# A change to a kernel

A Trainium2 kernel in raw Bass. Each change is traced through the code before it is run; then its result is given, and at the end why.

## The inputs

From the reference program:

~~~python
D_MODEL = 1024
BATCH = 1
SEQ = 256
DEPTH = 2
HEAD_DIM = 64
N_HEADS_A = 4
N_HEADS_B = 4
N_HEADS_C = 4
N_HEADS_D = 4
N_KV_D = 2
DIFF_DIM = HEAD_DIM // 2
IDX_HEADS = 8
IDX_DIM = 64
TOPK_MAX = 256
WINDOW = 128
BLOCK = 128
D_FF = 4 * D_MODEL
D_PLE = 256
ROPE_THETA = 10000.0
EPS = 1e-6
NEG_INF = -1e30
MIX_WIDTH = (N_HEADS_A + N_HEADS_B + N_HEADS_C + N_HEADS_D) * HEAD_DIM
SPLIT_WIDTHS = (
    N_HEADS_A * HEAD_DIM, N_HEADS_A * HEAD_DIM, N_HEADS_A * HEAD_DIM,
    IDX_HEADS * IDX_DIM, IDX_DIM, IDX_HEADS,
    N_HEADS_B * HEAD_DIM, N_HEADS_B * HEAD_DIM, N_HEADS_B * HEAD_DIM,
    N_HEADS_B,
    N_HEADS_C * HEAD_DIM, N_HEADS_C * HEAD_DIM, N_HEADS_C * HEAD_DIM,
    N_HEADS_D * HEAD_DIM, N_KV_D * HEAD_DIM, N_KV_D * HEAD_DIM,
)
D_IN = sum(SPLIT_WIDTHS)
ATTN_GROUPS = ((128, 1), (512, 4), (2048, 16))
N_GROUPS = len(ATTN_GROUPS)
HEADS_PER_GROUP = 6
N_ATTN_HEADS = N_GROUPS * HEADS_PER_GROUP
ATTN_WIDTH = N_ATTN_HEADS * HEAD_DIM
def setup_inputs(seed=0):
    out = dict(first_inputs(seed))
    for name, value in second_inputs(seed + 1).items():
        if name != "x":
            out[name + "_2"] = value
    return out
def setup_inputs(seed=0):
    import zlib
    import numpy as np
    out = dict(_drawn_inputs(seed))
    spreads = {}
    factors = {'lambda_q2': 5.467,
     'diff_subln': 2.851,
     'norm_pre_mlp': 2.765,
     'norm_post_mlp': 2.983,
     'rel_bias_2': 8.0,
     'b_in_2': 8.0,
     'sinks': 4.735}
    for name, (base, spread) in spreads.items():
        noise = np.random.default_rng([zlib.crc32(name.encode()), seed]).standard_normal(out[name].shape)
        drawn = base * np.exp(spread * noise) if base else spread * noise
        out[name] = __import__('jax').numpy.asarray(drawn.astype(out[name].dtype))
    for name, factor in factors.items():
        out[name] = (out[name] * factor).astype(out[name].dtype)
    return out
~~~

## The kernel

This version passes the check below. Parts that the changes do not touch are left out, as marked.

~~~python
import math
from contextlib import ExitStack
import numpy as np
import concourse.bass as bass
from concourse import mybir
F32 = mybir.dt.float32
F32R = mybir.dt.float32r
BF16 = mybir.dt.bfloat16
I32 = mybir.dt.int32
ALU = mybir.AluOpType
ACT = mybir.ActivationFunctionType
AX = mybir.AxisListType
P = 128
DM = 1024
S = 256
TILES = S // P
DEPTH = 2
KB = DM // P
# ... lines 19 to 23 left out
HD = 64
# ... lines 25 to 31 left out
B_Q, B_K, B_V, B_F = 1352, 1608, 1864, 2120
C_Q, C_K, C_V = 2124, 2380, 2636
D_Q, D_K, D_V = 2892, 3148, 3276
D_IN = 3404
# ... lines 36 to 42 left out
HG = 6
GROUPS = ((128, 1), (512, 4), (2048, 16))
# ... lines 45 to 54 left out
T_QK, T_JOB, T_MIX, T_N2, T_P, T_MLP, T_PX, TS1 = 4, 11, 30, 34, 38, 40, 56, 60
# ... lines 56 to 62 left out
SCALE = {"A": HD ** -0.5, "B": HD ** -0.5, "C": (HD // 2) ** -0.5, "D": HD ** -0.5, "E": HD ** -0.5}
# ... lines 64 to 76 left out
class Tally:
    def __init__(self, sem, per, credit=0, step=1):
        self.sem, self.per, self.credit, self.step = sem, per, credit, step
    def at(self, blk, layer, k):
        base = self.credit + (DEPTH * self.per[0] if blk else 0)
        return layer * (self.per[blk] * self.step) + (k + base) * self.step
def constants():
    i = np.arange(P)
    c = {}
    ident = np.eye(P, dtype=np.float32)
# ... lines 87 to 110 left out
    onehot = (np.arange(32)[:, None] == bucket[None]).astype(np.float32) * np.float32(HD ** 0.5)
    ok = np.concatenate([np.tile((dist >= 0) & (d <= w) & (d % s == 0), (HG, 1)) for w, s in GROUPS])
# ... lines 113 to 117 left out
def program(nc, a, out):
    bias_rows = nc.dram_tensor("bias_rows", (18, P, 512), F32, kind="Internal").ap()
    with ExitStack() as ctx:
        def sb(name, shape, dt=F32):
            return ctx.enter_context(nc.sbuf_tensor(name, shape, dt))
        def psum(name, shape):
            return ctx.enter_context(nc.psum_tensor(name, shape, F32))
        def sem(name):
            return ctx.enter_context(nc.semaphore(name))
# ... lines 127 to 129 left out
        X = sb("X", [P, TILES, DM])
# ... lines 131 to 137 left out
        arena = sb("arena", [P, 17100])
        def room(lo, *dims):
            n = int(np.prod(dims))
            ap = arena[:, lo:lo + n]
            if len(dims) == 1:
                return ap
            names = "abcd"[:len(dims)]
            kw = {names[i]: dims[i] for i in range(1, len(dims))}
            return ap.rearrange(f"p ({' '.join(names)}) -> p {' '.join(names)}", **kw)
        Z = room(0, TILES, D_IN)
# ... lines 148 to 183 left out
        ident = sb("ident", [P, P])
        identb = sb("identb", [P, P], BF16)
        maskb = sb("maskb", [P, 2, P], BF16)
        amask = sb("amask", [P, TILES, S], BF16)
        decay = sb("decay", [P, RH, 2, P])
        rowsb = decay[0:18].rearrange("p a b c -> p (a b c)")[:, 0:512]
        rowsb_of = lambda g: decay[HG * g:HG * g + HG].rearrange("p a b c -> p (a b c)")[:, 0:512]
        rot = sb("rot", [P, 2, TILES, P])
        cosd = sb("cosd", [P, TILES, 96])
        sind = sb("sind", [P, TILES, 96])
        freq = sb("freq", [P, 96])
        posi = sb("posi", [P, TILES], I32)
        posf = sb("posf", [P, TILES])
        small = sb("small", [P, 424])
# ... lines 198 to 206 stand in the diff
        IW = sb("IW", [P, TILES, IDX_HEADS])
        SCO = sb("SCO", [P, S])
        m8 = sb("m8", [P, 8])
        LF = sb("LF", [P, 5, TILES, 4])
        bns = sb("bns", [P, 4, 6])
        bna = sb("bna", [P, 4, 2])
        G = psum("G", [P, 4, 512])
        T = psum("T", [P, 2, 512])
        A = psum("A", [P, 2, 512])
        s_raw = [Tally(sem(f"s_raw{n}"), (UNITS1 // RAW, UNITS2 // RAW + more), step=16)
                 for n, more in enumerate((1, 1, FJ - 1, FJ - 1))]
# ... lines 218 to 221 left out
        s_evac = Tally(sem("s_evac"), (CH1, 29), credit=2)
# ... lines 223 to 225 left out
        s_x = Tally(sem("s_x"), (3, 2), credit=1)
        s_xh = Tally(sem("s_xh"), (3, 2), credit=1)
        s_ng = Tally(sem("s_ng"), (8, 0))
        s_sq = Tally(sem("s_sq"), (8, 0))
        s_ss = Tally(sem("s_ss"), (2, 0))
# ... lines 231 to 237 stand in the diff
        s_lg = Tally(sem("s_lg"), (2, 0))
        s_dot = Tally(sem("s_dot"), (3, 0))
# ... lines 240 to 252 left out
        s_pp = Tally(sem("s_pp"), (2, 0), credit=2)
# ... lines 254 to 261 left out
        s_yr = Tally(sem("s_yr"), (0, RH))
        s_sz = Tally(sem("s_sz"), (0, 8))
# ... lines 264 to 270 stand in the diff
        s_rot0 = sem("s_rot0")
        s_tab = sem("s_tab")
        s_ang = sem("s_ang")
        s_sin = sem("s_sin")
        s_bmm = sem("s_bmm")
        s_bvec = sem("s_bvec")
        s_brow = sem("s_brow")
        s_dec = sem("s_dec")
        s_seen = sem("s_seen")
        s_tile = sem("s_tile")
# ... lines 281 to 287 stand in the diff
                sp.wait_ge(s_lo.sem, s_lo.at(blk, L, u - RAW + 1))
                dst = raw[:, slot, 0:kb * cols].rearrange("p (k n) -> p k n", n=cols)
                return sp.dma_start(dst, src).then_inc(s_raw[slot].sem, 16)
# ... lines 291 to 308 stand in the diff
                    for c in range(2):
                        for k in range(2):
# ... lines 311 to 319 left out
                for n, name in enumerate(("norm_post_mix", "norm_post_mlp")):
                    sp.dma_start(gains[:, n:n + 1, :], a[name][bass.ds(L, 1), :].partition_broadcast(P)).then_inc(
                        s_gain.sem, 16)
                sp.dma_start(PB[:], a["p"][bass.ds(L, 1)].rearrange("l b (m p) d -> p (l b m) d", p=P)).then_inc(
# ... lines 324 to 342 left out
            sp.wait_ge(s_mix.sem, s_mix.at(0, DEPTH, 0))
            with sp.Fori(0, DEPTH) as L:
# ... lines 345 to 368 left out
                for n, name in enumerate(("ln1_g_2", "ln1_b_2")):
                    sp.dma_start(gains[:, n:n + 1, :], a[name][bass.ds(L, 1), :].partition_broadcast(P)).then_inc(
# ... lines 371 to 399 left out
                sp.wait_ge(s_x.sem, s_x.at(1, L, 1))
                for n, name in enumerate(("ln2_g_2", "ln2_b_2")):
                    sp.dma_start(gains[:, n:n + 1, :], a[name][bass.ds(L, 1), :].partition_broadcast(P)).then_inc(
                        s_gain.sem, 16)
            for m, done in enumerate((s_xh, s_x)):
                sp.wait_ge(done.sem, done.at(1, DEPTH, 0))
                sp.dma_start(out.rearrange("b (m p) d -> p (b m) d", p=P)[:, m], X[:, m]).then_inc(s_out, 16)
# ... lines 407 to 451 left out
        def _(pe):
# ... lines 453 to 507 left out
            def turn_ahead(blk, L, t, n):
                pe.wait_ge(s_xh.sem, s_xh.at(blk, L, n))
                row_turn(blk, L, t, 0)
            def first_chunk(blk, L, c, t, x, group=0):
                for m in range(TILES):
                    for k in range(2):
                        if (m, k) == (0, 1):
                            pe.wait_ge(s_x.sem, s_x.at(blk, L, x))
# ... lines 516 to 554 left out
            def pair_turn(L, q, kt):
                m = JOBS2[q][1]
                pe.wait_ge(s_exp.sem, s_exp.at(1, L, q + 1))
                pe.wait_ge(s_o.sem, s_o.at(1, L, q))
# ... lines 559 to 569 stand in the diff
                rows = slice(m * P, (m + 1) * P)
                if kind == "A":
# ... lines 572 to 575 left out
                if kind == "B":
                    pe.wait_ge(s_const3, 48)
                    pe.wait_ge(s_lf.sem, s_lf.at(0, L, 3))
                pe.wait_ge(s_exp.sem, s_exp.at(0, L, q - 1))
                for u in range(4):
                    if kind == "C":
                        qb, kb = 13 + u // 2, 15 + u // 2
                        part = slice(32 * (2 * x + u % 2), 32 * (2 * x + u % 2) + 32)
                    else:
                        qb, kb = {"A": (5 + u // 2, 7 + u // 2), "B": (9 + u // 2, 11 + u // 2),
                                  "D": (17 + u // 2, 19 + u // 2)}[kind]
                        part = slice(HD * (u % 2), HD * (u % 2) + HD)
# ... lines 588 to 603 left out
            def logits2(L, q):
# ... lines 605 to 607 left out
                for g in range(3):
                    for h in range(2):
                        part = slice(HD * h, HD * (h + 1))
# ... lines 611 to 614 left out
            def run_jobs(blk, L, jobs, t0, logits, probs, beside=None):
                for q in range(len(jobs) + 2):
# ... lines 617 to 622 left out
                    if 1 <= q <= len(jobs):
# ... lines 624 to 630 stand in the diff
                    pe.wait_ge(s_evac.sem, s_evac.at(0, L, c - 1))
                    chunk(0, L, 0, 2 * c, c % 2)
                zb = lambda col: [Z[:, m, col:col + P] for m in range(TILES)]
# ... lines 634 to 637 left out
                def dots(m, heads, n_dot):
                    n = (m + 1) * P
                    for h in heads:
                        part = slice(HD * (h % 2), HD * (h % 2) + HD)
# ... lines 642 to 694 left out
                pe.wait_ge(s_tfree.sem, s_tfree.at(0, L, T_N2))
# ... lines 696 to 716 left out
                pe.wait_ge(s_pp.sem, s_pp.at(0, L, 1))
# ... lines 718 to 721 left out
                pe.wait_ge(s_pp.sem, s_pp.at(0, L, 2))
                last_pair(0, L, [(U_PLE1 + 3 + k, XH, XL, UK * k, UK, bank_pair(0), k == 0, k == 1) for k in range(2)],
                          lambda: turn_ahead(0, L, TS1, 3))
            with pe.Fori(0, DEPTH) as L:
# ... lines 726 to 769 left out
                def outputs(h):
# ... lines 771 to 773 left out
                    nc.tensor.matmul(A[:, 1], SCT[:, h, S:S + P], v(1), start=False, stop=True).then_inc(s_ro.sem, 1)
# ... lines 775 to 846 left out
        def _(act):
            def act_(out_, in_, func, **kw):
                return nc.scalar.activation(out_, in_, func, **kw)
            def hi(blk, L, i, c):
# ... lines 851 to 853 left out
                act_(whi[:, c % PARTS, 0:n], raw[:, slot, 0:n], ACT.Copy).then_inc(s_hi.sem, 1)
# ... lines 855 to 869 left out
            def row_hi(blk, L, t, m, gain=None):
                for b in range(2):
                    tt = t + 2 * m + b
                    act.wait_ge(s_t.sem, s_t.at(blk, L, tt + 1))
                    src = T[:, tt % 2, :].rearrange("p (k s) -> p k s", s=P)
                    dst = XH[:, UK * b:UK * b + UK, m * P:(m + 1) * P]
                    if gain is None:
                        ins = act_(dst, src, ACT.Copy)
                    else:
                        for k in range(UK):
                            ins = act_(dst[:, k, :], src[:, k, :], ACT.Copy, scale=gain[:, UK * b + k:UK * b + k + 1])
                    ins.then_inc(s_thi.sem, 1)
# ... lines 882 to 888 left out
            def root(blk, L, k, norm, n, m=0):
                act.wait_ge(s_ms.sem, s_ms.at(blk, L, k))
                act_(stat[:, 1, norm, m:m + n], stat[:, 0, norm, m:m + n], ACT.Sqrt).then_inc(s_sd.sem, 1)
            def exps(blk, L, q, jobs, probs):
# ... lines 893 to 897 left out
                for u in range(4):
                    ins = act_(probs[:, q % 2, u, 0:n], logit(q, u)[:, 0:n], ACT.Exp, bias=nm[:, q, u:u + 1],
                               scale=SCALE[kind], accum_out=ls[:, q, u:u + 1])
                ins.then_inc(s_exp.sem, 1)
            def pair_exps(L, q):
                m = JOBS2[q][1]
                act.wait_ge(s_nm.sem, s_nm.at(1, L, q + 1))
                for h in range(2):
                    ins = act_(PR2[m][:, h], PR2[m][:, h], ACT.Exp, bias=nm[:, q, h:h + 1], scale=SCALE["E"],
                               accum_out=ls[:, q, h:h + 1])
                ins.then_inc(s_exp.sem, 1)
            def pair_copies(L, q):
                m = JOBS2[q][1]
                for kt in range(m + 1):
                    for h in range(2):
# ... lines 913 to 941 stand in the diff
                    ins = act_(room(12288, TILES, DM)[:, m], X[:, m, :], ACT.Square, accum_out=stat[:, 0, 0, m:m + 1])
                ins.then_inc(s_ss.sem, 1)
                root(0, L, 1, 0, 2)
                def project(i, c, cols=COLS):
                    act.wait_ge(s_used.sem, s_used.at(0, L, 4 * i + 2 * c + 2))
                    for m in range(TILES):
                        dst = Z[:, m, c * COLS:c * COLS + cols] if isinstance(i, int) else \
                            Z[:, m, bass.ds(i * 1024 + c * COLS, cols)]
                        src = pair(2 if c == CH1 - 1 else c % 2)[:, m, 0:cols]
                        ins = act_(dst, src, ACT.Copy, scale=stat[:, 2, 0, m:m + 1])
                    ins.then_inc(s_evac.sem, 1)
                act.wait_ge(s_rs.sem, s_rs.at(0, L, 1))
# ... lines 954 to 959 stand in the diff
                    act.wait_ge(s_rlf.sem, s_rlf.at(0, L, m))
                    dst = RL[:, heads[0]:heads[0] + len(heads), 0:n].rearrange("p (j b) s -> p b j s", b=2)
                    act_(dst, A[:, :, 0:nj * n].rearrange("p b (j s) -> p b j s", s=n), ACT.Relu).then_inc(s_rl.sem, 1)
# ... lines 963 to 972 left out
                act_(LF[:, 1], LF[:, 1], ACT.Exp).then_inc(s_lg.sem, 1)
# ... lines 974 to 976 left out
                act_(LF[:, 2], LF[:, 2], ACT.Ln).then_inc(s_lg.sem, 1)
# ... lines 978 to 993 left out
                turn_hi(0, L, 0, T_MIX + 2, UK, XH[:, UK:KB])
                def square(k, m, n, bank):
                    act_(room(8192, 2, TILES, COLS)[:, n, m], pair(bank)[:, m, :], ACT.Square,
# ... lines 997 to 999 left out
                square(2, 0, 0, 1)
# ... lines 1001 to 1013 stand in the diff
                ins.then_inc(s_ss.sem, 1)
                root(0, L, 5, 3, 2)
                act.wait_ge(s_rs.sem, s_rs.at(0, L, 2))
                def inner(i, j, used, bank=0):
                    act.wait_ge(s_used.sem, s_used.at(0, L, 4 * i + used))
                    for m in range(TILES):
                        ins = act_(H[:, m, :], pair(bank)[:, m, :], ACT.Relu, scale=stat[:, 2, 3, m:m + 1])
# ... lines 1021 to 1037 left out
                act_(PP[:, :, 0:COLS], pair(0), ACT.Copy).then_inc(s_pp.sem, 1)
# ... lines 1039 to 1050 left out
                act_(PP[:, :, COLS:DM], pair(0), ACT.Copy).then_inc(s_pp.sem, 1)
                hi(0, L, 0, U_PLE1 + 2)
                row_hi(0, L, T_PX, 1)
                his(0, L, 0, U_PLE1 + 3, U_PLE1 + 4)
                def sigmoid(n, m):
                    act_(SG[:, m], pair(1 - n)[:, m], ACT.Sigmoid).then_inc(s_sg.sem, 1)
                act.wait_ge(s_sgf.sem, s_sgf.at(0, L, 0))
                act.wait_ge(s_used.sem, s_used.at(0, L, U_PLE1 + 3))
                sigmoid(0, 0)
                sigmoid(0, 1)
# ... lines 1061 to 1070 stand in the diff
                hi(*nxt, 0, 1)
                row_hi(*nxt, 0, 1, gain)
            for L in range(DEPTH):
# ... lines 1074 to 1093 left out
                def gate(c, func, dst, src):
                    act.wait_ge(s_evac.sem, s_evac.at(1, L, c + 1))
                    act_(dst, src, func).then_inc(s_sz.sem, 1)
# ... lines 1097 to 1123 left out
                def inner2(i, j, used, bank=0):
                    act.wait_ge(s_used.sem, s_used.at(1, L, 4 * i + used))
                    act_(H2, pair(bank)[:, :, 0:256], ACT.Silu).then_inc(s_act.sem, 1)
# ... lines 1127 to 1141 left out
                if L + 1 < DEPTH:
                    hi(1, L + 1, 0, 0)
                    row_hi(1, L + 1, 0, 0)
                    hi(1, L + 1, 0, 1)
                root(1, L, 8, 3, 1, 1)
                if L + 1 < DEPTH:
                    row_hi(1, L + 1, 0, 1)
# ... lines 1149 to 1157 stand in the diff
            half = 16
            while half:
                for n in range(2):
                    v = lamv[:, n * 128:n * 128 + 64].rearrange("p (l d) -> p l d", d=32)
                    dst = v[:, :, 0:half] if half > 1 else lsum[:, 2 * n:2 * n + 2].unsqueeze(2)
                    ins = tt(dst, v[:, :, 0:half], v[:, :, half:2 * half], ALU.add)
                if half > 1:
# ... lines 1165 to 1179 stand in the diff
            pool.drain()
# ... lines 1181 to 1197 stand in the diff
                rope(pool, nc.gpsimd, RTP, A_K, 4, HD, 0).then_inc(s_prope.sem, 1)
                pool.drain()
# ... lines 1200 to 1206 left out
                rope(pool, nc.gpsimd, RTP, D_K, 2, HD, 0)
# ... lines 1208 to 1213 left out
            pool.wait_ge(s_bvec, 1)
            for g in range(3):
                pool.dma_start(bias_rows[g::3], rowsb_of(g).unsqueeze(1).to_broadcast([HG, P, 512])).then_inc(s_brow, 16)
            pool.wait_ge(s_brow, 48)
            pool.dma_start(decay[:], a["c_decay"]).then_inc(s_dec, 16)
            for L in range(DEPTH):
                def bias_tiles(j, free):
                    pool.wait_ge(*free)
                    pool.sem_inc(s_tile, 1)
# ... lines 1223 to 1228 left out
        def _(dve):
            tt, ts, stt = nc.vector.tensor_tensor, nc.vector.tensor_scalar, nc.vector.scalar_tensor_tensor
            def lo(blk, L, i, c):
                n, slot = size(blk, c), c % RAW
                dve.wait_ge(s_hi.sem, s_hi.at(blk, L, 4 * i + c + 1))
                tt(wlo[:, c % PARTS, 0:n], raw[:, slot, 0:n], whi[:, c % PARTS, 0:n].bitcast(F32),
                   ALU.subtract).then_inc(s_lo.sem, 1)
            def los(blk, L, i, *cs):
                for c in cs:
                    lo(blk, L, i, c)
# ... lines 1239 to 1258 left out
            def row_lo(blk, L, t, m, b, gain=None):
                tt_ = t + 2 * m + b
                dve.wait_ge(s_thi.sem, s_thi.at(blk, L, split_no(blk, tt_) + 1))
                src = T[:, tt_ % 2, :].rearrange("p (k s) -> p k s", s=P)
                hx, lx = (x[:, UK * b:UK * b + UK, m * P:(m + 1) * P] for x in (XH, XL))
                if gain is None:
                    ins = tt(lx, src, hx.bitcast(F32), ALU.subtract)
                else:
                    for k in range(UK):
                        ins = stt(out=lx[:, k, :], in0=src[:, k, :], scalar=gain[:, UK * b + k:UK * b + k + 1],
                                  in1=hx[:, k, :].bitcast(F32), op0=ALU.mult, op1=ALU.subtract)
                ins.then_inc(s_tfree.sem, 1)
            def row_los(blk, L, t, m, gain=None):
                for b in range(2):
                    row_lo(blk, L, t, m, b, gain)
            def mean(norm, n, width):
                return ts(stat[:, 0, norm, 0:n], stat[:, 0, norm, 0:n], 1.0 / width, EPS, ALU.mult, ALU.add)
            def row_mean(norm, m):
# ... lines 1277 to 1279 left out
                ts(st, st, 1.0 / DM, EPS, ALU.mult, ALU.add).then_inc(s_ms.sem, 1)
# ... lines 1281 to 1283 left out
            def prep(blk, L, q, jobs):
                kind, m, _ = jobs[q]
                n = (m + 1) * P
                dve.wait_ge(s_log.sem, s_log.at(blk, L, q + 1))
                g = G[:, 2 * (q % 2):2 * (q % 2) + 2, :].rearrange("p b (h s) -> p h b s", s=S)
# ... lines 1289 to 1300 stand in the diff
                if m == 0:
                    dve.wait_ge(s_br[j % 2].sem, s_br[j % 2].at(1, L, j // 2 + 1))
                dve.wait_ge(s_log.sem, s_log.at(1, L, q + 1))
                dve.sem_inc(s_seen, 1)
                for h in range(2):
                    bias = BR[j % 2][:, 3 * h:3 * h + 3, P * (1 - m):S].bitcast(F32)
                    nc.vector.tensor_tensor_reduce(PR2[m][:, h], logit_set(q, h), bias, 1.0, 2 * NEG, ALU.add, ALU.max,
                                                   mx[:, q, h:h + 1])
                dve.drain()
                ts(nm[:, q, 0:2], mx[:, q, 0:2], -SCALE["E"], None, ALU.mult).then_inc(s_nm.sem, 1)
            def pair_outputs(L, q):
# ... lines 1312 to 1315 left out
                tt(YA[:, m, 2 * j * HD:2 * (j + 1) * HD].rearrange("p (h d) -> p h d", h=2),
                   heads_out(q).rearrange("p (h d) -> p h d", h=2),
                   rl[:, q, 0:2].unsqueeze(2).to_broadcast([P, 2, HD]), ALU.mult).then_inc(s_o.sem, 1)
            def copy_turned(blk, L, q, jobs, t0, dst):
                kind, m, _ = jobs[q]
                w = 4 * P
                for kt in range(m + 1):
                    t = t0 + job_banks(jobs, q) + kt
                    dve.wait_ge(s_t.sem, s_t.at(blk, L, t + 1))
                    nc.vector.tensor_copy(dst[:, q % 2, kt, 0:w], T[:, t % 2, 0:w]).then_inc(s_tfree.sem, 1)
            def outputs(blk, L, q, jobs):
                kind, m, x = jobs[q]
                dve.wait_ge(s_pv.sem, s_pv.at(blk, L, q + 1))
                if kind == "D":
                    tt(ls[:, q, :], ls[:, q, :], es[:, q, :], ALU.add)
# ... lines 1331 to 1333 left out
                src = A[:, q % 2, 0:4 * HD].rearrange("p (u d) -> p u d", d=HD)
                by = rl[:, q, :].unsqueeze(2).to_broadcast([P, 4, HD])
                if kind != "C":
                    dst = Z[:, m, MIX0 + MIXCOL[kind]:MIX0 + MIXCOL[kind] + 4 * HD].rearrange("p (u d) -> p u d", d=HD)
# ... lines 1338 to 1344 stand in the diff
                dve.drain()
                two = CB.rearrange("p (h m d) -> p h m d", m=2, d=HD)
                tt(CO[:, m, :, :].rearrange("p (h x) d -> p h x d", x=2)[:, :, x, :], two[:, :, 0, :], two[:, :, 1, :], ALU.add).then_inc(s_o.sem, 1)
            def run_jobs(blk, L, jobs, t0, dst, beside=None):
                for q in range(len(jobs) + 2):
# ... lines 1350 to 1354 left out
                        outputs(blk, L, q - 2, jobs)
                    if beside:
# ... lines 1357 to 1392 stand in the diff
                tt(NG[:, m, cols], pair(bank)[:, m, :], gains[:, row, cols], ALU.mult).then_inc(s_ng.sem, 1)
            def add_normed(norm, m):
                dve.drain()
                for c in range(2):
                    xc = X[:, m, c * COLS:(c + 1) * COLS]
# ... lines 1398 to 1411 stand in the diff
                rope(dve, nc.vector, RT, A_IQ, 9, HD, 0)
                ts(IW[:], Z[:, :, A_IW:A_IW + IDX_HEADS], IDX_HEADS ** -0.5 * HD ** -0.5, None, ALU.mult)
                dve.drain()
                for r in range(2):
                    ins = nc.vector.tensor_copy(DUP[:, :, r * HD:(r + 1) * HD], Z[:, :, A_IK:A_IK + HD])
                ins.then_inc(s_rope.sem, 1)
                los(0, L, 0, 8, 9, 10)
# ... lines 1419 to 1437 left out
                def mask(m):
# ... lines 1439 to 1441 left out
                    ts(sc, sc, TAKEN / 2, NEG, ALU.is_gt, ALU.mult)
                    dve.drain()
# ... lines 1444 to 1452 stand in the diff
                        ts(LF[:, 3], LF[:, 0], 0.0, None, ALU.min)
                        return
                    dve.wait_ge(s_lg.sem, s_lg.at(0, L, step))
                    if step == 1:
                        ts(LF[:, 2], LF[:, 1], 1.0, None, ALU.add).then_inc(s_lf.sem, 1)
                        return
                    tt(LF[:, 3], LF[:, 3], LF[:, 2], ALU.subtract)
                    dve.drain()
                    ts(LF[:, 4], LF[:, 3], -1.0 / SCALE["B"], None, ALU.mult).then_inc(s_lf.sem, 1)
# ... lines 1462 to 1472 left out
                def beside(q):
                    if q == 0:
                        lo(0, L, 0, 13)
                    elif q == 3:
                        dve.wait_ge(s_evac.sem, s_evac.at(0, L, CH1))
                        rope(dve, nc.vector, RT, D_Q, 4, HD, 0).then_inc(s_rope.sem, 1)
# ... lines 1479 to 1489 left out
                nc.vector.tensor_reduce(stat[:, 0, 1, :], CS.rearrange("p m h d -> p (m h) d"), AX.X, ALU.add)
                dve.drain()
                mean(1, 8, HD).then_inc(s_ms.sem, 1)
# ... lines 1493 to 1495 left out
                tt(co, co, stat[:, 2, 1, :].unsqueeze(2).to_broadcast([P, 8, HD]), ALU.mult)
                dve.drain()
# ... lines 1498 to 1504 stand in the diff
                lo(0, L, 0, U_OUT + 3)
# ... lines 1506 to 1508 left out
                row_mean(2, 0)
# ... lines 1510 to 1525 stand in the diff
                dve.drain()
                def inner(i, j, bank=0):
                    dve.wait_ge(s_act.sem, s_act.at(0, L, i + j + 1))
                    for m in range(TILES):
                        ins = stt(out=H[:, m, :], in0=pair(bank)[:, m, :], scalar=stat[:, 2, 3, m:m + 1], in1=H[:, m, :],
# ... lines 1531 to 1561 left out
                row_los(0, L, T_PX, 1)
                los(0, L, 0, U_PLE1 + 3, U_PLE1 + 4)
                def gated_add(n, m):
# ... lines 1565 to 1570 left out
                    return tt(X[:, m, cols], X[:, m, cols], TMP[:, m], ALU.add)
# ... lines 1572 to 1578 stand in the diff
                row_lo(*nxt, 0, 0, 1, gain)
                gated_add(1, 1).then_inc(s_x.sem, 1)
                lo(*nxt, 0, 1)
                row_los(*nxt, 0, 1, gain)
            for L in range(DEPTH):
                def project(i, c, dst, cols=COLS):
# ... lines 1585 to 1587 left out
                    tt(dst, pair(bank)[:, :, 0:cols], BIN[:, c % 2, 0:cols].unsqueeze(1).to_broadcast([P, TILES, cols]),
                       ALU.add).then_inc(s_evac.sem, 1)
# ... lines 1590 to 1598 left out
                tt(ZV[:, :, 0:256], pair(0)[:, :, 256:512], half[:, :, 256:512], ALU.add).then_inc(s_evac.sem, 1)
# ... lines 1600 to 1633 left out
                def decayed(h):
                    dve.wait_ge(s_sc.sem, s_sc.at(1, L, h + 1))
                    tt(SCT[:, h, 0:S], A[:, h % 2, 0:S], decay[:, h].rearrange("p a b -> p (a b)"), ALU.mult)
                    tt(SCT[:, h, S:S + P], A[:, h % 2, S:S + P], decay[:, h, 0], ALU.mult).then_inc(s_sd2.sem, 1)
# ... lines 1638 to 1646 left out
                def normalise(h):
# ... lines 1648 to 1655 left out
                    ts(stat[:, 0, h % 2, 0:2], b[:, :, 1], LN_EPS, None, ALU.add).then_inc(s_ms.sem, 1)
# ... lines 1657 to 1690 left out
                for n in range(2):
# ... lines 1692 to 1695 left out
                    tt(mc, mc, TMP2, ALU.add).then_inc(s_m.sem, 1)
# ... lines 1697 to 1709 left out
                def row_spread(norm, m):
# ... lines 1711 to 1713 left out
                    ts(stat[:, 0, norm, m:m + 1], bna[:, m, 1:2], LN_EPS, None, ALU.add).then_inc(s_ms.sem, 1)
                def row_norm(k, norm, m):
# ... lines 1716 to 1724 left out
                    ins.then_inc((s_xh, s_x)[m].sem, 1)
# ... lines 1726 to 1789 left out
~~~

## The check

Each version is built for the chip and then run in the instruction-level simulator with its race detector on. The run must end, and the outputs must be finite and agree with the reference within bounds. A version can fail by a data race, a semaphore race, a deadlock, NaN or inf, wrong values, a read of memory that it has not written, or a refusal by the build. The simulator fills memory that was never written with NaN and refuses most reads of bytes that still belong to an earlier tile. The race detector takes semaphore waits and drains, with what follows from them, as order. Queue order serves between TensorE's matmuls and transposes, except in the row-tile case below; on another engine it does not order a compute instruction's write after an earlier compute instruction's read, whatever the distance. It also counts as data races, when nothing orders them, two engines on one PSUM bank and 32-partition quadrant, reads included; two matmuls from different row tiles of one tiling mode into one bank and quadrant; and two Pool instructions in which different Q7 cores both read or both write the same 16 partitions, the cores being counted from each operand's start partition. A wait on an engine's compute instruction covers its earlier compute instructions. Most reads of SBUF or PSUM bytes last written under another tensor's name are refused, padding included.

## Change 1, to the kernel above

~~~diff
--- before.py
+++ after.py
@@ -198,9 +198,8 @@
         bforget, sink = small[:, 0:8], small[:, 8:16]
         subln, lamv, lamc = small[:, 16:144], small[:, 144:400], small[:, 400:404]
         lsum, lam = small[:, 404:408], small[:, 408:410]
-        cur = sb("cur", [P, 90])
+        sink8 = sb("sink8", [P, 8])
         pre = sb("pre", [P, 2, DEPTH, KB])
-        prec = sb("prec", [P, 2, KB])
         stat = sb("stat", [P, 3, 5, 8])
         mx, nm, ls = (sb(n, [P, 12, 4]) for n in ("mx", "nm", "ls"))
         rl, es, ds_ = (sb(n, [P, 12, 4]) for n in ("rl", "es", "ds_"))
@@ -231,7 +230,7 @@
         s_ms = Tally(sem("s_ms"), (7, 8))
         s_sd = Tally(sem("s_sd"), (7, 8))
         s_rs = Tally(sem("s_rs"), (2, 0))
-        s_cur = Tally(sem("s_cur"), (2, 0))
+        s_cur = sem("s_cur")
         s_rope = Tally(sem("s_rope"), (2, 0))
         s_prope = Tally(sem("s_prope"), (3, 0))
         s_lf = Tally(sem("s_lf"), (3, 0))
@@ -264,7 +263,12 @@
         s_m = Tally(sem("s_m"), (0, 2))
         s_yb = Tally(sem("s_yb"), (0, 4))
         s_xin = sem("s_xin")
+        s_xin1 = sem("s_xin1")
+        s_gin = sem("s_gin")
+        s_pret = sem("s_pret")
+        s_pre = sem("s_pre")
         s_const = sem("s_const")
+        s_lamin = sem("s_lamin")
         s_const2 = sem("s_const2")
         s_const3 = sem("s_const3")
         s_bconst = sem("s_bconst")
@@ -281,7 +285,11 @@
         s_le = sem("s_le")
         s_out = sem("s_out")
         block = ctx.enter_context(nc.Block())
-        N_CONST, N_CONST2 = 7, 4
+        relb, onehot = arena[0:32, 7600:7618], arena[0:32, 7680:8192]
+        ok = arena[0:18, 8192:9216].rearrange("p (a b) -> p a b", a=2)
+        masks = room(9216, 2, P)
+        turns, part = room(9500, TILES, 96), room(9700, TILES, 96)
+        rowgain = arena[0:2 * DEPTH * KB, 9900:10028]
         @block.sync
         def _(sp):
             def unit(blk, L, u, src, kb, cols, slot):
@@ -291,18 +299,14 @@
             def rows(w, L, r0, kb, c0, cols):
                 return w[bass.ds(L, 1), r0:r0 + kb * P, :][:, :, bass.ds(c0, cols)].rearrange(
                     "l (k p) n -> p (l k) n", p=P)
-            def const(dst, src, sem_=s_const):
+            def first(dst, src, sem_):
                 sp.dma_start(dst, src).then_inc(sem_, 16)
-            with nc.allow_non_contiguous_dma(reason="small parameters"):
-                const(freq[:], a["c_freq"].partition_broadcast(P))
-                const(posi[:], a["positions"].rearrange("b (m p) -> p (b m)", p=P))
-                const(X[:], a["x"].rearrange("b (m p) d -> p (b m) d", p=P), s_xin)
-                const(ident[:], a["c_ident"], s_xin)
-                for n, name in enumerate(("norm_pre_mix", "norm_pre_mlp")):
-                    const(pre[:, n], a[name].rearrange("l (k p) -> p l k", p=P), s_xin)
-                for n, name in enumerate(("lambda_q1", "lambda_k1", "lambda_q2", "lambda_k2")):
-                    const(lamv[:, n * 64:n * 64 + 64], a[name].rearrange("l n -> (l n)").partition_broadcast(P))
-                const(lamc, a["c_lam"].partition_broadcast(P))
+            xrows = a["x"].rearrange("b (m p) d -> p (b m) d", p=P)
+            first(ident[:], a["c_ident"], s_xin)
+            first(X[:, 0], xrows[:, 0], s_xin)
+            for n, name in enumerate(("norm_pre_mix", "norm_pre_mlp")):
+                first(rowgain[n * DEPTH * KB:(n + 1) * DEPTH * KB], a[name].rearrange("l (k p) -> (l k) p", p=P), s_gin)
+            first(X[:, 1], xrows[:, 1], s_xin1)
             with sp.Fori(0, DEPTH) as L:
                 w = a["w_in"]
                 with sp.Fori(0, 3) as i:
@@ -559,11 +563,7 @@
                 for h in range(2):
                     t = T2_JOB + job_banks(JOBS2, q) + 2 * kt + h
                     transposes(1, L, 0, t, [PR2[m][:, h, g, kt * P:(kt + 1) * P] for g in range(3)])
-            pe.wait_ge(s_bconst, 48)
-            nc.tensor.matmul(T[0:18, 0, :], arena[0:32, 256:274], arena[0:32, 512:1024], start=True, stop=True).then_inc(s_bmm, 1)
             pe.sem_inc(s_used.sem, s_used.credit)
-            pe.wait_ge(s_xin, 64)
-            pe.wait_ge(s_bvec, 1)
             def logits1(L, q):
                 kind, m, x = JOBS1[q]
                 n = (m + 1) * P
@@ -624,7 +624,12 @@
                         job_turn(blk, L, q - 1, jobs, t0, probs)
                     if q >= 2:
                         job_outputs(blk, L, q - 2, jobs, t0)
+            pe.wait_ge(s_xin, 32)
+            pe.wait_ge(s_gin, 32)
+            nc.tensor.transpose(A[:, 0, 0:2 * DEPTH * KB], rowgain, ident[0:2 * DEPTH * KB, 0:2 * DEPTH * KB]).then_inc(s_pret, 1)
             turn_ahead(0, 0, 0, 0)
+            pe.wait_ge(s_bconst, 48)
+            nc.tensor.matmul(A[0:18, 1, :], relb, onehot, start=True, stop=True).then_inc(s_bmm, 1)
             with pe.Fori(0, DEPTH) as L:
                 first_chunk(0, L, 0, 0, 0)
                 for c in range(1, 4):
@@ -913,29 +918,22 @@
                         t = T2_JOB + job_banks(JOBS2, q) + 2 * kt + h
                         act.wait_ge(s_t.sem, s_t.at(1, L, t + 1))
                         act_(PT2[m][:, h, kt], T[:, t % 2, 0:384], ACT.Copy).then_inc(s_tfree.sem, 1)
-            def const(dst, src, sem_=s_const2):
-                act.dma_start(dst, src).then_inc(sem_, 16)
             with nc.allow_non_contiguous_dma(reason="small parameters"):
-                const(arena[0:32, 256:274], a["rel_bias_2"], s_bconst)
-                const(arena[0:32, 512:1024], a["c_onehot"], s_bconst)
-                const(arena[0:18, 1024:2048].rearrange("p (a b) -> p a b", a=2), a["c_ok"], s_bconst)
-                const(room(0, 2, P), a["c_masks"])
-                const(bforget, a["b_forget"].rearrange("l n -> (l n)").partition_broadcast(P))
-                const(sink, a["sinks"].rearrange("l n -> (l n)").partition_broadcast(P))
-                const(subln, a["diff_subln"].rearrange("l n -> (l n)").partition_broadcast(P))
+                for dst, src in ((relb, "rel_bias_2"), (onehot, "c_onehot"), (ok, "c_ok")):
+                    act.dma_start(dst, a[src]).then_inc(s_bconst, 16)
             act.sem_inc(s_exp.sem, s_exp.credit)
-            act.wait_ge(s_tab, 1)
-            act_(lsum, lsum, ACT.Exp).then_inc(s_le, 1)
-            act.wait_ge(s_ang, 1)
-            act_(cosd[:], sind[:], ACT.Sin, scale=0.5)
-            act.drain()
-            act_(sind[:], sind[:], ACT.Sin).then_inc(s_sin, 1)
-            act.wait_ge(s_xin, 64)
+            act.wait_ge(s_pre, 1)
+            row_hi(0, 0, 0, 0, pre[:, 0, 0])
             hi(0, 0, 0, 0)
-            act.wait_ge(s_cur.sem, s_cur.at(0, 0, 1))
-            row_hi(0, 0, 0, 0, prec[:, 0])
             hi(0, 0, 0, 1)
-            row_hi(0, 0, 0, 1, prec[:, 0])
+            row_hi(0, 0, 0, 1, pre[:, 0, 0])
+            def tables():
+                act.wait_ge(s_tab, 1)
+                act_(lsum, lsum, ACT.Exp).then_inc(s_le, 1)
+                act.wait_ge(s_ang, 1)
+                act_(cosd[:], sind[:], ACT.Sin, scale=0.5)
+                act.drain()
+                act_(sind[:], sind[:], ACT.Sin).then_inc(s_sin, 1)
             for L in range(DEPTH):
                 act.wait_ge(s_x.sem, s_x.at(0, L, 0))
                 for m in range(TILES):
@@ -954,6 +952,8 @@
                 for c in range(3):
                     his(0, L, 0, 2 * c + 2, 2 * c + 3)
                     project(0, c)
+                    if (L, c) == (0, 1):
+                        tables()
                 def relus(n_dot, m, heads):
                     n, nj = (m + 1) * P, len(heads) // 2
                     act.wait_ge(s_dot.sem, s_dot.at(0, L, n_dot))
@@ -1001,13 +1001,13 @@
                 square(2, 0, 1, 0)
                 root(0, L, 3, 2, 1, 0)
                 hi(0, L, 0, U_MLP)
-                row_hi(0, L, T_N2, 0, prec[:, 1])
+                row_hi(0, L, T_N2, 0, pre[:, 1, L])
                 act.wait_ge(s_used.sem, s_used.at(0, L, U_OUT + 4))
                 square(2, 1, 0, 1)
                 square(2, 1, 1, 0)
                 root(0, L, 4, 2, 1, 1)
                 hi(0, L, 0, U_MLP + 1)
-                row_hi(0, L, T_N2, 1, prec[:, 1])
+                row_hi(0, L, T_N2, 1, pre[:, 1, L])
                 act.wait_ge(s_x.sem, s_x.at(0, L, 1))
                 for m in range(TILES):
                     ins = act_(room(12288, TILES, DM)[:, m], X[:, m, :], ACT.Square, accum_out=stat[:, 0, 3, m:m + 1])
@@ -1061,10 +1061,8 @@
                 act.wait_ge(s_sgf.sem, s_sgf.at(0, L, 1))
                 act.wait_ge(s_half.sem, s_half.at(0, L, 3))
                 sigmoid(1, 0)
-                nxt, gain = ((0, L + 1), prec[:, 0]) if L + 1 < DEPTH else ((1, 0), None)
+                nxt, gain = ((0, L + 1), pre[:, 0, L + 1]) if L + 1 < DEPTH else ((1, 0), None)
                 hi(*nxt, 0, 0)
-                if gain is not None:
-                    act.wait_ge(s_cur.sem, s_cur.at(0, L + 1, 1))
                 row_hi(*nxt, 0, 0, gain)
                 act.wait_ge(s_used.sem, s_used.at(0, L, U_PLE1 + 5))
                 sigmoid(1, 1)
@@ -1149,9 +1147,21 @@
         @block.gpsimd
         def _(pool):
             tt, ts = nc.gpsimd.tensor_tensor, nc.gpsimd.tensor_scalar
+            def const(dst, src, sem_):
+                pool.dma_start(dst, src).then_inc(sem_, 16)
+            with nc.allow_non_contiguous_dma(reason="small parameters"):
+                const(freq[:], a["c_freq"].partition_broadcast(P), s_const)
+                const(posi[:], a["positions"].rearrange("b (m p) -> p (b m)", p=P), s_const)
+                for n, name in enumerate(("lambda_q1", "lambda_k1", "lambda_q2", "lambda_k2")):
+                    const(lamv[:, n * 64:n * 64 + 64], a[name].rearrange("l n -> (l n)").partition_broadcast(P), s_lamin)
+                const(lamc, a["c_lam"].partition_broadcast(P), s_lamin)
+                const(masks, a["c_masks"], s_const2)
+                const(bforget, a["b_forget"].rearrange("l n -> (l n)").partition_broadcast(P), s_const2)
+                const(sink, a["sinks"].rearrange("l n -> (l n)").partition_broadcast(P), s_const2)
+                const(subln, a["diff_subln"].rearrange("l n -> (l n)").partition_broadcast(P), s_const2)
             for dst, src in ((tri, "c_tri"), (causal, "c_causal"), (rot[:], "c_rot")):
-                pool.dma_start(dst, a[src]).then_inc(s_const3, 16)
-            pool.wait_ge(s_const, 16 * N_CONST)
+                const(dst, a[src], s_const3)
+            pool.wait_ge(s_lamin, 80)
             for n in range(2):
                 tt(lamv[:, n * 128:n * 128 + 64], lamv[:, n * 128:n * 128 + 64], lamv[:, n * 128 + 64:n * 128 + 128], ALU.mult)
             pool.drain()
@@ -1165,15 +1175,16 @@
                     pool.drain()
                 half //= 2
             ins.then_inc(s_tab, 1)
-            part = room(2900, TILES, 96)
             pool.wait_ge(s_le, 1)
             tt(lam, lsum[:, 0:2], lsum[:, 2:4], ALU.subtract)
             pool.drain()
             tt(lam, lam, lamc[:, 0:2], ALU.add)
-            pool.wait_ge(s_const2, 16 * N_CONST2)
+            pool.wait_ge(s_const2, 64)
+            ts(sink8[:], sink, 1.0 / SCALE["D"], None, ALU.mult)
             for n in range(DEPTH):
                 ts(subln[:, n * HD:(n + 1) * HD], subln[:, n * HD:(n + 1) * HD], lamc[:, 2 + n:3 + n], None, ALU.mult)
             pool.drain()
+            pool.sem_inc(s_cur, 1)
             pool.sem_inc(s_pp.sem, s_pp.credit)
             pool.wait_ge(s_sin, 1)
             tt(part, cosd[:], cosd[:], ALU.mult)
@@ -1181,17 +1192,8 @@
             ts(cosd[:], part, -2.0, 1.0, ALU.mult, ALU.add)
             ts(sind[:, :, 0:32], sind[:, :, 0:32], -1.0, None, ALU.mult)
             ts(sind[:, :, 64:80], sind[:, :, 64:80], -1.0, None, ALU.mult).then_inc(s_rot0, 1)
-            pool.wait_ge(s_xin, 64)
+            pool.drain()
             for L in range(DEPTH):
-                pool.wait_ge(s_pp.sem, s_pp.at(0, L, 0))
-                nc.gpsimd.tensor_copy(prec[:], pre[:, :, bass.ds(L, 1), :].rearrange("p n l k -> p (n l) k")).then_inc(
-                    s_cur.sem, 1)
-                nc.gpsimd.tensor_copy(cur[:, 0:4], bforget[:, bass.ds(L * 4, 4)])
-                nc.gpsimd.tensor_copy(cur[:, 4:8], sink[:, bass.ds(L * 4, 4)])
-                nc.gpsimd.tensor_copy(cur[:, 12:13], lam[:, bass.ds(L, 1)])
-                nc.gpsimd.tensor_copy(cur[:, 16:80], subln[:, bass.ds(L * HD, HD)])
-                pool.drain()
-                ts(cur[:, 8:12], cur[:, 4:8], 1.0 / SCALE["D"], None, ALU.mult).then_inc(s_cur.sem, 1)
                 pool.wait_ge(s_evac.sem, s_evac.at(0, L, 1))
                 rope(pool, nc.gpsimd, RTP, A_Q, 4, HD, 0)
                 pool.drain()
@@ -1289,12 +1291,12 @@
                 nc.vector.tensor_reduce(mx[:, q, :].rearrange("p (h b) -> p h b", b=2), g[:, :, :, 0:n], AX.X, ALU.max)
                 dve.drain()
                 if kind == "D":
-                    tt(mx[:, q, :], mx[:, q, :], cur[:, 8:12], ALU.max)
+                    tt(mx[:, q, :], mx[:, q, :], sink8[:, 4 * L:4 * L + 4], ALU.max)
                     dve.drain()
                 ins = ts(nm[:, q, :], mx[:, q, :], -SCALE[kind], None, ALU.mult)
                 if kind == "D":
                     dve.drain()
-                    ins = tt(ds_[:, q, :], cur[:, 4:8], nm[:, q, :], ALU.add)
+                    ins = tt(ds_[:, q, :], sink[:, 4 * L:4 * L + 4], nm[:, q, :], ALU.add)
                 ins.then_inc(s_nm.sem, 1)
             def pair_prep(L, q):
                 _, m, j = JOBS2[q]
@@ -1338,7 +1340,7 @@
                     tt(dst, src, by, ALU.mult).then_inc(s_o.sem, 1)
                     return
                 odd = rl[:, q, :].rearrange("p (h m) -> p h m", m=2)[:, :, 1]
-                ts(odd, odd, cur[:, 12:13], -1.0, ALU.mult, ALU.mult)
+                ts(odd, odd, lam[:, L:L + 1], -1.0, ALU.mult, ALU.mult)
                 dve.drain()
                 both = CB.rearrange("p (u d) -> p u d", d=HD)
                 tt(both, src, by, ALU.mult)
@@ -1357,36 +1359,39 @@
                         beside(q)
             for t in (s_lo, s_tfree, s_evac, s_rlf, s_o, s_sgf):
                 dve.sem_inc(t.sem, t.credit)
-            dve.wait_ge(s_const, 16 * N_CONST)
-            nc.vector.tensor_copy(posf[:], posi[:])
-            dve.drain()
-            turns = room(2700, TILES, 96)
-            for m in range(TILES):
-                ts(sind[:, m, :], freq[:], posf[:, m:m + 1], None, ALU.mult)
-            dve.drain()
-            magic = 12582912.0
-            ts(turns, sind[:], 1.0 / (2 * math.pi), magic, ALU.mult, ALU.add)
-            dve.drain()
-            ts(turns, turns, magic, None, ALU.subtract)
-            c1 = 6.28125
-            c2 = float(np.float32(round((2 * math.pi - c1) * 2 ** 21) / 2 ** 21))
-            for c in (c1, c2, 2 * math.pi - c1 - c2):
-                dve.drain()
-                stt(out=sind[:], in0=turns, scalar=-c, in1=sind[:], op0=ALU.mult, op1=ALU.add)
-            dve.drain()
-            ts(sind[:], sind[:], 3.1415925, -3.1415925, ALU.min, ALU.max).then_inc(s_ang, 1)
-            dve.wait_ge(s_const2, 16 * N_CONST2)
-            ok = arena[0:18, 1024:2048].rearrange("p (a b) -> p a b", a=2)
-            dve.wait_ge(s_bmm, 1)
-            tt(rowsb, T[0:18, 0, :], ok[:, 0], ALU.mult)
-            dve.drain()
-            tt(rowsb, rowsb, ok[:, 1], ALU.add).then_inc(s_bvec, 1)
-            nc.vector.tensor_copy(maskb[:], room(0, 2, P))
-            dve.wait_ge(s_xin, 64)
+            dve.wait_ge(s_xin, 32)
+            dve.sem_inc(s_xh.sem, 1)
+            dve.wait_ge(s_pret, 1)
+            nc.vector.tensor_copy(pre[:].rearrange("p n l k -> p (n l k)"), A[:, 0, 0:2 * DEPTH * KB]).then_inc(s_pre, 1)
+            dve.wait_ge(s_xin1, 16)
+            dve.sem_inc(s_x.sem, 1)
             nc.vector.tensor_copy(identb[:], ident[:])
             dve.drain()
-            dve.sem_inc(s_xh.sem, 1)
-            dve.sem_inc(s_x.sem, 1)
+            def angles():
+                dve.wait_ge(s_const, 32)
+                nc.vector.tensor_copy(posf[:], posi[:])
+                dve.drain()
+                for m in range(TILES):
+                    ts(sind[:, m, :], freq[:], posf[:, m:m + 1], None, ALU.mult)
+                dve.drain()
+                magic = 12582912.0
+                ts(turns, sind[:], 1.0 / (2 * math.pi), magic, ALU.mult, ALU.add)
+                dve.drain()
+                ts(turns, turns, magic, None, ALU.subtract)
+                c1 = 6.28125
+                c2 = float(np.float32(round((2 * math.pi - c1) * 2 ** 21) / 2 ** 21))
+                for c in (c1, c2, 2 * math.pi - c1 - c2):
+                    dve.drain()
+                    stt(out=sind[:], in0=turns, scalar=-c, in1=sind[:], op0=ALU.mult, op1=ALU.add)
+                dve.drain()
+                ts(sind[:], sind[:], 3.1415925, -3.1415925, ALU.min, ALU.max).then_inc(s_ang, 1)
+            def bias_vectors():
+                dve.wait_ge(s_bmm, 1)
+                tt(rowsb, A[0:18, 1, :], ok[:, 0], ALU.mult)
+                dve.drain()
+                tt(rowsb, rowsb, ok[:, 1], ALU.add).then_inc(s_bvec, 1)
+                dve.wait_ge(s_const2, 64)
+                nc.vector.tensor_copy(maskb[:], masks)
             def times_gain(L, norm, row, m, n, bank):
                 cols = slice(n * COLS, (n + 1) * COLS)
                 dve.wait_ge(s_sq.sem, s_sq.at(0, L, 2 * (norm - 2) + 2 * m + n + 1))
@@ -1398,14 +1403,20 @@
                     ins = stt(out=xc, in0=NG[:, m, c * COLS:(c + 1) * COLS], scalar=stat[:, 2, norm, m:m + 1],
                               in1=xc, op0=ALU.mult, op1=ALU.add)
                 ins.then_inc((s_xh, s_x)[m].sem, 1)
-            row_los(0, 0, 0, 0, prec[:, 0])
+            row_los(0, 0, 0, 0, pre[:, 0, 0])
             los(0, 0, 0, 0, 1)
-            row_los(0, 0, 0, 1, prec[:, 0])
+            row_los(0, 0, 0, 1, pre[:, 0, 0])
             for L in range(DEPTH):
                 dve.wait_ge(s_ss.sem, s_ss.at(0, L, 1))
                 mean(0, 2, DM).then_inc(s_ms.sem, 1)
                 invert(0, L, 1, 0, 2).then_inc(s_rs.sem, 1)
-                los(0, L, 0, *range(2, 8))
+                los(0, L, 0, 2, 3)
+                if L == 0:
+                    angles()
+                los(0, L, 0, 4, 5)
+                if L == 0:
+                    bias_vectors()
+                los(0, L, 0, 6, 7)
                 dve.wait_ge(s_evac.sem, s_evac.at(0, L, 3))
                 dve.wait_ge(s_rot0, 1)
                 dve.wait_ge(s_const3, 48)
@@ -1444,9 +1455,9 @@
                     tt(amask[:, m, 0:n], sc, causal[:, m, 0:n], ALU.min).then_inc(s_am.sem, 1)
                 def gates(step):
                     if step == 0:
-                        dve.wait_ge(s_cur.sem, s_cur.at(0, L, 2))
+                        dve.wait_ge(s_cur, 1)
                         dve.wait_ge(s_evac.sem, s_evac.at(0, L, 5))
-                        tt(LF[:, 0], Z[:, :, B_F:B_F + 4], cur[:, 0:4].unsqueeze(1).to_broadcast([P, TILES, 4]), ALU.add)
+                        tt(LF[:, 0], Z[:, :, B_F:B_F + 4], bforget[:, 4 * L:4 * L + 4].unsqueeze(1).to_broadcast([P, TILES, 4]), ALU.add)
                         dve.drain()
                         stt(out=LF[:, 1], in0=LF[:, 0], scalar=-1.0, in1=LF[:, 0], op0=ALU.mult,
                             op1=ALU.min).then_inc(s_lf.sem, 1)
@@ -1498,7 +1509,7 @@
                 c0 = MIX0 + MIXCOL["C"]
                 for m in range(TILES):
                     ins = tt(Z[:, m, c0:c0 + 256].rearrange("p (h d) -> p h d", d=HD), CO[:, m],
-                             cur[:, 16:80].unsqueeze(1).to_broadcast([P, 4, HD]), ALU.mult)
+                             subln[:, L * HD:(L + 1) * HD].unsqueeze(1).to_broadcast([P, 4, HD]), ALU.mult)
                 ins.then_inc(s_mix.sem, 1)
                 lo(0, L, 0, U_OUT + 2)
                 turn_lo(0, L, 0, T_MIX + 2, UK, XH[:, UK:KB], XL[:, UK:KB])
@@ -1510,16 +1521,16 @@
                 invert(0, L, 3, 2, 1, 0)
                 add_normed(2, 0)
                 lo_half(0, L, U_MLP, 0)
-                row_lo(0, L, T_N2, 0, 0, prec[:, 1])
+                row_lo(0, L, T_N2, 0, 0, pre[:, 1, L])
                 lo_half(0, L, U_MLP, 1)
-                row_lo(0, L, T_N2, 0, 1, prec[:, 1])
+                row_lo(0, L, T_N2, 0, 1, pre[:, 1, L])
                 times_gain(L, 2, 0, 1, 0, 1)
                 times_gain(L, 2, 0, 1, 1, 0)
                 row_mean(2, 1)
                 invert(0, L, 4, 2, 1, 1)
                 add_normed(2, 1)
                 lo(0, L, 0, U_MLP + 1)
-                row_los(0, L, T_N2, 1, prec[:, 1])
+                row_los(0, L, T_N2, 1, pre[:, 1, L])
                 dve.wait_ge(s_ss.sem, s_ss.at(0, L, 2))
                 mean(3, 2, DM).then_inc(s_ms.sem, 1)
                 invert(0, L, 5, 3, 2).then_inc(s_rs.sem, 1)
@@ -1572,7 +1583,7 @@
                 gated_add(0, 0)
                 gated_add(0, 1)
                 gated_add(1, 0).then_inc(s_xh.sem, 1)
-                nxt, gain = ((0, L + 1), prec[:, 0]) if L + 1 < DEPTH else ((1, 0), None)
+                nxt, gain = ((0, L + 1), pre[:, 0, L + 1]) if L + 1 < DEPTH else ((1, 0), None)
                 lo_half(*nxt, 0, 0)
                 row_lo(*nxt, 0, 0, 0, gain)
                 lo_half(*nxt, 0, 1)
~~~

### Trace

1. Hunks in order.
- Buffers: `cur` and `prec` go; `sink8` [P,8] comes.
- Semaphores: `s_cur` becomes a plain semaphore; `s_xin1`, `s_gin`, `s_pret`, `s_pre`, `s_lamin` are added.
- Start-up scratch moves in `arena` to columns 7600–10028: `relb`, `onehot`, `ok`, `masks`, `turns`, `part`, `rowgain`.
- SP: loads ident, X in two halves, and the gains as rows.
- PE: transposes `rowgain` into `A[:, 0]`; the bias matmul moves from T to `A[:, 1]`.
- ACT: only three bias DMAs; `row_hi` takes `pre`; `tables()` runs after project(0,1) of layer 0.
- Pool: takes over the small DMAs, writes `sink8`, loses the per-layer copies.
- DVE: copies `pre` from PSUM; `angles()` and `bias_vectors()` move between `los`; readers of `cur` and `prec` use `sink8`, `sink`, `lam`, `bforget`, `subln`, `pre`.

2. Do the scratch ranges overlap? `relb` is 7600–7618, `onehot` 7680–8192, `ok` 8192–9216 (2×512), `masks` 9216–9472, `turns` 9500–9692, `part` 9700–9892, `rowgain` 9900–10028. They are disjoint. Z ends at 2×3404 = 6808, so projections in layer 0 no longer meet them. The early ACT Square writes `room(12288, TILES, DM)`, columns 12288–14336, clear as well. Growth in space is negative: 450 − … `cur` 360 B and `prec` 64 B go, `sink8` 32 B comes.

3. Gains mapping. `rowgain[n*16:(n+1)*16]` takes "l (k p) -> (l k) p", so row n·16+l·8+k holds gain l, block k. The transpose of [32,128] with `ident[0:32, 0:32]` writes `A[:, 0, 0:32]`, [128,32]; the DVE copy flattens `pre` as (n l k), the same order. `pre[:, 0, L]` is [P,8], and `gain[:, UK*b+k:...]` slices it legally. L is a Python int in ACT and DVE (`for L in range(DEPTH)`).

4. Order of those bytes. PE waits `s_xin, 32` (ident, X half 0; two full DMAs) and `s_gin, 32` (two full DMAs). DVE waits `s_pret, 1`, copies, and increments `s_pre`; ACT waits `s_pre, 1` before `row_hi`. Does DVE read its own `pre` too soon as a scalar in `row_los`? The `dve.drain()` after the `identb` copy stands between, so this closes.

5. PSUM. T, G and A fill 4+2+2 banks. While DVE reads A bank 0, PE writes `A[0:18, 1, :]`, another bank, so no conflict. Both PE operations have K = 32 starting at partition 0, the same row tile. DVE reads bank 1 after `s_bmm`. When does PE next write A? The index `dots` need rope results; DVE issues that rope and its `s_rope` increment after `bias_vectors()`, and a wait on it covers the earlier reads. Chunk CH1-1, if it uses A as pair 2, comes later still on PE.

6. X halves. `s_xh` gets 1 after `s_xin` 32; `turn_ahead` waits `s_xh.at(0,0,0)` = 1, and reads tile 0 and `ident`. `s_x` gets 1 after `s_xin1` 16; `first_chunk` and the ACT Square wait `s_x` = 1. Tile 1 is therefore landed, and tile 0 is covered because DVE waited for it first.

7. Start-up cycle? PE: transpose, two tile turns on T's two credits, then `s_bconst` 48 from three ACT DMAs issued at once. ACT: `row_hi` tile 0, `hi` 0, `hi` 1, `row_hi` tile 1. DVE: `row_los` tile 0, `los` 0 and 1, `row_los` tile 1. DVE's `los(0,1)` need only `hi` 0 and 1, which ACT issues before the second `row_hi`; PE's turns of tile 1 need `s_tfree` from `row_los` tile 0. No cycle.

8. Can `tables()` lock up? ACT, layer 0: his 2,3; project 0; his 4,5; project 1 (waits `s_used` for units 0–3); tables; his 6,7. DVE: los 2,3; angles; los 4,5; bias_vectors; los 6,7. Project 1 needs los 2,3, before angles. Tables needs `s_ang`, which follows los 2,3 and `s_const` 32 (freq, posi). Pool gives `s_tab` after `s_lamin` 80 = 4 lambdas + `lamc`, before it waits `s_le`. bias_vectors needs `s_bmm` and `s_const2` 64 = masks, bforget, sink, subln. Everything required precedes its waiter. `s_rot0` follows `s_sin`; DVE waits for it only after `s_evac` 3, after tables on ACT.

9. Data in those helpers. `ok` landed by `s_bconst`, seen by PE and passed on through `s_bmm`. `sind` goes DVE → `s_ang` → ACT (with a drain before the in-place Sin) → `s_sin` → Pool → `s_rot0`. Pool's new `drain()` before its loop orders its own cosd/sind writes ahead of `rope`, replacing the drain lost with the copies. `maskb` precedes los 6,7, on which PE's later chunks wait.

10. Pool parameters. `sink8`, `subln` and `lam` are written, then `pool.drain()`, then `sem_inc(s_cur, 1)`; DVE waits `s_cur, 1` in `gates(0)`, the place where the removed per-layer wait stood. `sink` and `bforget` are DMA-only and DVE waited `s_const2` 64 itself. Slices 4L..4L+4, L·64..(L+1)·64 and L..L+1 fit 8, 128 and 2 columns. `sink8` holds sink/SCALE, what `cur[:, 8:12]` held.

11. Layer 1 on Pool loses its `s_pp` wait. The next wait is `s_evac.at(0,1,1)` = 7 + 3 = 10, while layer 0 gives at most 2 + 7 = 9. Only ACT's first layer-1 projection meets it, after that engine's `s_x` wait on layer 0's end. The layer-wise overwrite of `cur`/`prec` no longer exists, so the removed `s_cur` waits protected nothing else. Does the `s_pp` credit still precede ACT's increments? It precedes `s_rot0`, which DVE waits on before rope, long before PP is filled.

12. One open place: the placement of `RTP`, Pool's rope scratch, is left out. Pool's first rope may run before `bias_vectors` reads `ok` and `masks` at 8192–9472, since its waits, the last of them `s_sin` and `s_evac`, do not follow those reads. If `RTP` lay there, a race would follow; nothing printed puts it there. In `block` functions, `part` in PE is local to nested functions, so the shared name does not clash.

13. Weighing. No fault is established. The riskiest new access is DVE's read of `A[0:18, 1, :]` in layer 0 against PE's later use of A, closed by `s_rope` following it on DVE. The remaining doubt is the hidden scratch layout of step 12, which would give a data race. The forecast is a pass.

Verdict before the run: it passes the check (chance of passing: 81 in 100).

### Result

The version passed the check. It also gave the right result on a Trainium2 chip.

## Why change 1 passed

A near version failed with a data race:

~~~text
RaceCondition: Single-core race (core 0)
READ(sind) without proper synchronization with prior op WRITE(sind) which is Pool instruction #39, but this READ is only synchronized with Pool instructions through #37.
Prior Instruction I-7101 :  PL TensorScalarPtr out=[dt.float32@sind_set:[[192, 128], [96, 2], [1, 32]]] in=[dt.float32@sind_set:[[192, 128], [96, 2], [1, 32]], -1] op0=AluOpType.mult reverse0=False op1=AluOpType.bypass reverse1=False apply_transpose=False is_tensor_scalar_addr=False is_scalar_tensor_tensor=False is_tensor_tensor_scan=False negate_second_output=False 
[cut]
~~~

From that version to this one:

~~~diff
--- before.py
+++ after.py
@@ -1193,4 +1193,5 @@
             ts(sind[:, :, 0:32], sind[:, :, 0:32], -1.0, None, ALU.mult)
             ts(sind[:, :, 64:80], sind[:, :, 64:80], -1.0, None, ALU.mult).then_inc(s_rot0, 1)
+            pool.drain()
             for L in range(DEPTH):
                 pool.wait_ge(s_evac.sem, s_evac.at(0, L, 1))
~~~

The change could most easily have broken at Pool's rope tables. The old layer loop held `pool.drain()` after the `cur` copies, so the writes of `cosd` and `sind` were drained before `rope(pool, nc.gpsimd, RTP, A_Q, 4, HD, 0)`. Deleting the copies deletes that drain, and the next wait, on `s_evac`, concerns ACT and not Pool's own writes. The added `pool.drain()` before `for L in range(DEPTH)` restores the order.

The near version differs by this line alone. Its message names write #39 of `sind`, a multiply by -1 over 32 columns, which matches `ts(sind[:, :, 0:32], ...)`, and a read synchronised only through #37. The reader is cut off; it is likely Pool's first rope, because DVE waits `s_rot0`, whose increment sits on the later `sind` write.

The rule comes from the check: waits and drains count as order, and queue order does not serve on Pool. What the near version does on a chip was not run. The Trainium skill's GPSIMD page says a later Pool instruction may start while other cores still write, with the hazard for partitions another core wrote; the rope body is left out.

The trace in hindsight. The forecast was right. Step 9 decided it: "Pool's new `drain()` before its loop orders its own cosd/sind writes ahead of `rope`", naming the drain that was lost, and the near version confirms it. Two figures slipped without bearing on the argument: step 5 gives the banks out of order (`G` has four, `T` and `A` two each), and the 450 in step 2 is stray (424 B go, 32 B come). Recounted: scratch ends at column 10028, Z at 6808, the layer-1 `s_evac` wait is 10 against at most 9, and `s_const2` and `s_lamin` reach 64 and 80. Step 5 rested on PE's left-out wait before the index dots, step 7 on the left-out body of `row_turn` and T's credits, and step 12 on the left-out `RTP`. The pass settles those doubts for the check: no race or deadlock was found. Step 13 ranked the `A[0:18, 1, :]` read as riskiest, while the run points to the Pool drain.

To carry over. When a per-layer copy block is removed from a Pool stream, check whether its drain also ordered earlier Pool writes before later Pool reads, and whether a drain still stands between them.
